# A change to a kernel

A Trainium2 kernel in Tile. Each change is traced through the code before it is run; then its result is given, and at the end why.

## The inputs

From the reference program:

~~~python
D_MODEL = 1024
BATCH = 1
SEQ = 256
DEPTH = 2
HEAD_DIM = 64
MOBA_HEADS = 8
SB_HEADS = 8
MOBA_WIDTH = MOBA_HEADS * HEAD_DIM
SB_WIDTH = SB_HEADS * HEAD_DIM
ATTN_IN = 3 * (MOBA_WIDTH + SB_WIDTH)
ATTN_OUT = MOBA_WIDTH + SB_WIDTH
MOBA_BLOCK = 256
MOBA_TOPK = 3
MOBA_Q_CHUNK = 32
SB_Q_BLOCK = 128
ROPE_THETA = 500000.0
ROPE_DIMS = HEAD_DIM // 4
GDN_HEADS = 8
GDN_HEAD_DIM = 128
GDN_WIDTH = GDN_HEADS * GDN_HEAD_DIM
GDN_IN = 4 * GDN_WIDTH + 2 * GDN_HEADS
GDN_CONV = 4
GDN_CHUNK = 64
FFN_HIDDEN = -(-8 * D_MODEL // (3 * 256)) * 256
N_EVEN = (DEPTH + 1) // 2
N_ODD = DEPTH // 2
EPS = 1e-6
CTX_LEN = 256
GRID_W = 64
D_FF = 2816
N_MOD = 9
D_MIX = 1024
F_GROUPS = 4
F_GROUP_DIM = 64
F_W = F_GROUPS * F_GROUP_DIM
CONV_HEADS = 4
CONV_HEAD_DIM = 64
CONV_W = CONV_HEADS * CONV_HEAD_DIM
CONV_K = 3
MLA_HEADS = 8
QK_NOPE = 64
QK_ROPE = 32
V_DIM = 64
Q_LORA = 384
KV_LORA = 256
MLA_OUT = MLA_HEADS * V_DIM
ROPE_BASE = 10000.0
AXIS_ROPE = QK_ROPE // 2
Q_BLOCK = 128
def setup_inputs(seed=0):
    out = dict(first_inputs(seed))
    for name, value in second_inputs(seed + 1).items():
        if name != "x":
            out[name + "_2"] = value
    return out
def setup_inputs(seed=0):
    import zlib
    import numpy as np
    out = dict(_drawn_inputs(seed))
    spreads = {}
    factors = {'norm_mix_g': 2.749,
     'gdn_norm_g': 4.95,
     'ctx_2': 3.817,
     'ffn1_norm_2': 8.0,
     'mix_norm_2': 5.676,
     'q_norm_2': 38.927,
     'kv_norm_2': 41.057,
     'ffn2_norm_2': 42.153,
     'final_norm_2': 8.129}
    for name, (base, spread) in spreads.items():
        noise = np.random.default_rng([zlib.crc32(name.encode()), seed]).standard_normal(out[name].shape)
        drawn = base * np.exp(spread * noise) if base else spread * noise
        out[name] = jnp.asarray(drawn.astype(out[name].dtype))
    for name, factor in factors.items():
        out[name] = (out[name] * factor).astype(out[name].dtype)
    return out
~~~

## The kernel

This version passes the check below. Parts that the changes do not touch are left out, as marked.

~~~python
import math
from contextlib import ExitStack
import numpy as np
import concourse.bass as bass
import concourse.tile as tile
from concourse import mybir
F32 = mybir.dt.float32
F32R = mybir.dt.float32r
I32 = mybir.dt.int32
AF = mybir.ActivationFunctionType
OP = mybir.AluOpType
AX = mybir.AxisListType
T = 256
D = 1024
KT = D // 128
FT = 2816 // 128
EPS = 1e-6
THIRDS = [(0, 8), (8, 15), (15, 22)]
UNIT = 1024
NEG = -1.0e30
LOG_SET = "natural_log_exp_and_others"
SILU_SET = "silu_and_others"
ATTN_SCALE = 96.0 ** -0.5
def _mods(name, l, ch):
    return [("mod", (name, l, ch, m), [(name + "_t", l, ch * 1024 + m * 128, 0, 1024)]) for m in range(KT)]
def _cols(key, name, l, c0, w=128, kts=KT):
    return ("mat", key, [(name, l, kt * 128, c0, w) for kt in range(kts)])
def _rows(key, name, l, m, k0, k1):
    return ("mat", key, [(name, l, k * 128, m * 128, 128) for k in range(k0, k1)])
def _place(units, mods, room):
    room = [room(i, u[1]) for i, u in enumerate(units)]
    out, k, c, total = [], 0, 0.0, sum(room)
    for u, w in zip(units, room):
        out.append(u)
        c += w
        while k < len(mods) and c * len(mods) >= (k + 1 - 1e-6) * total:
            out.append(mods[k])
            k += 1
    assert k == len(mods)
    return out
def _ffn_room(a, b):
    return lambda i, key: (1.0 if key[1] == "o" else 0.5) if a <= i < b else 0.0
def _ffn_units(key, win, wout, l):
    u = []
    for t, (j0, j1) in enumerate(THIRDS):
        for j in range(j0, j1):
            u.append(_cols((key, "g", j), win, l, j * 128))
            u.append(_cols((key, "u", j), win, l, 2816 + j * 128))
        for m in range(KT):
            u.append(_rows((key, "o", t, m), wout, l, m, j0, j1))
    return u
# ... lines 52 to 68 left out
    def A(l, *chs):
        return sum([_mods("ada_w", l, c) for c in chs], [])
    def B(l, *chs):
        return sum([_mods("w_mod_2", l, c) for c in chs], [])
# ... lines 73 to 84 left out
    rows = [("rows", ("ada_w", 0, 0, kt), [("ada_w", 0, kt * 128, 0, 1024)]) for kt in range(KT)]
# ... lines 86 to 105 left out
PLAN = plan()
WIDTH = [sum(b[4] for b in x[2]) for x in PLAN]
OFFS = np.concatenate([[0], np.cumsum([w * 128 for w in WIDTH])]).tolist()
WTOTAL = OFFS[-1]
def pack_weights(inp):
# ... lines 111 to 118 left out
    arr["w_kr"] = np.tile(inp["w_in_2"][:, :, 1664:1696], (1, 1, 4))
# ... lines 120 to 134 left out
def _vec(v):
    return np.ascontiguousarray(v.reshape(-1, 128).T)
COLS = {}
def _col_plan():
    o = 0
    for name, n in (("norm_mix_g", 16), ("norm_ffn_g", 16), ("ada_b", 96), ("final_norm_g", 8),
                    ("gdn_conv", 96), ("gdn_norm_g", 1), ("a_log", 1), ("dt", 1), ("c", 8),
                    ("b_mod_2", 144), ("ffn1_norm_2", 16), ("mix_norm_2", 16), ("ffn2_norm_2", 16),
                    ("final_norm_2", 8), ("conv_w_2", 12), ("q_norm_2", 6), ("kv_norm_2", 4),
                    ("inv_freq", 1)):
        COLS[name] = (o, n)
        o += n
    return o
NCOL = _col_plan()
def pack_cols(i):
    def pad(v):
        p = np.zeros((128, 1), np.float32)
        p[:v.size, 0] = v
        return p
    def lay(v):
        return np.concatenate([_vec(v[l]) for l in range(v.shape[0])], axis=1)
    conv1 = i["gdn_conv_w"][0].reshape(4, 24, 128).transpose(2, 1, 0).reshape(128, 96)
    conv2 = i["conv_w_2"].reshape(2, 3, 2, 128).transpose(3, 0, 2, 1).reshape(128, 12)
    inv = np.float32(500000.0) ** (-np.arange(8, dtype=np.float32) * np.float32(2.0) / np.float32(16.0))
# ... lines 159 to 169 left out
def constants():
# ... lines 171 to 184 left out
    st = np.where(p[:, None] < p[None, :], 0.0, NEG)
# ... lines 186 to 215 left out
    for g in range(2):
        s = slice(64 * g, 64 * g + 64)
        dd[s, 64 * g:64 * g + 64] = np.cos(ad) / 128.0
        dd[s, 128 + 64 * g:128 + 64 * g + 64] = np.sin(ad) / 128.0
    c["dft_d"] = dd
    f = np.float32
    row, col = (n // 64).astype(f), (n % 64).astype(f)
    inv = f(1.0) / (f(10000.0) ** (np.arange(0, 16, 2, dtype=f) / f(16.0)))
    ang = np.stack([row[:, None] * inv, col[:, None] * inv], 1).astype(f)
    ang = ang[:, np.array([0, 0, 1, 1]), :].reshape(256, 32).T
    c["rope2"] = np.concatenate([np.tile(np.cos(ang), (4, 1)), np.tile(np.sin(ang), (4, 1))], 1)
    return {k: np.ascontiguousarray(v.astype(np.float32)) for k, v in c.items()}
CONST = constants()
CONST_GROUPS = (("ident", "triu", "half", "rot1"),
                ("tril", "trimid", "upper", "m_causal", "m_sb", "m_lev"),
                ("rot2", "dft_n", "dft_d", "rope2"))
class Unit:
    def __init__(self, hi, lo):
        self.hi, self.lo = hi, lo
PHASES = {
    "attn": {"h": (512, 8), "qz": (512, 6), "v": (512, 4), "u": (256, 4), "og": (512, 8), "pz": (768, 3),
             "sm": (512, 2), "e": (768, 1), "pt": (768, 1), "tab": (512, 1), "t": (256, 2)},
    "ffn1": {"hb": (KT * 520, 1), "t": (256, 2), "s": (256, 4), "hid": (512, 11), "cnd": (1024, 2), "junk": (1024, 1)},
    "ffn2": {"h": (512, 16), "t": (256, 4), "s": (512, 2), "hid": (512, 18), "cnd": (1024, 2), "junk": (1024, 1)},
    "gdn": {"h": (512, 8), "t": (256, 2), "qk": (512, 5), "v": (256, 5), "at": (384, 4), "lt": (384, 4),
            "vb": (256, 4), "dec": (384, 2), "kb": (256, 1), "m": (512, 2), "dt": (512, 3), "d": (512, 2),
            "y": (512, 2), "uu": (512, 2), "os": (512, 4)},
    "mix": {"h": (512, 18), "t": (256, 2), "raw": (512, 6), "tmp": (512, 5), "o": (512, 8), "pt": (512, 4), "ru": (256, 1)},
}
LEAD = 2
AHEAD = 2
TAIL = 3
class Builder:
    RAW, SPL = 9, 5
    LOOK, LOOKS = 12, 3
    def __init__(self, tc, es, a):
        self.tc, self.nc, self.a = tc, tc.nc, a
        def pool(name, bufs=1, **k):
            return es.enter_context(tc.tile_pool(name=name, bufs=bufs, **k))
# ... lines 255 to 259 left out
        self.sm = pool("small", 8)
        self.pp = pool("psum", space=bass.MemoryType.PSUM)
        self.pos = self.pd = self.ps = 0
        self.raw, self.spl = {}, {}
# ... lines 264 to 268 left out
    def phase(self, name):
        if self.pes is not None:
            self.pes.close()
        self.pes = ExitStack()
        if name:
            self.tags = PHASES[name]
            self.wp = self.pes.enter_context(self.tc.tile_pool(name=name, bufs=1, reuse_waits="tile"))
    def named(self, tag):
        self.nt += 1
        return f"{tag}_{self.nt}"
    def t(self, tag, n=None, dt=F32):
        pool, (c, b) = (self.ep, self.early[tag]) if tag in self.early else (self.wp, self.tags[tag])
        return pool.tile([128, n or c], dt, name=self.named(tag), tag=tag, bufs=b)
    def col(self, n):
        return self.sm.tile([128, n], F32, name=self.named("s"), tag="s")
    def keep(self, n, name):
        return self.cp.tile([128, n], F32, name=name)
    def nrm(self, tag, n, bufs):
        return self.np_.tile([128, n], F32, name=self.named(tag), tag=tag, bufs=bufs)
    def psum(self, tag, bufs):
        return self.pp.tile([128, 512], F32, name=self.named("p" + tag), tag=tag, bufs=bufs)
    def mm(self):
        return self.psum("mm", 3)
    def ax(self):
        return self.psum("ax", 4)
    def pump(self, look=LOOK):
        nc = self.nc
        while self.pd < min(len(PLAN), self.pos + look):
            n, i = WIDTH[self.pd], self.pd
            t = self.rp.tile([128, UNIT], F32, name=f"r{i}", tag="raw")
# ... lines 299 to 302 left out
        while i < self.pd and ahead < self.LOOKS:
            if PLAN[i][0] == "mat":
                ahead += 1
                if i >= self.ps:
                    n = WIDTH[i]
                    r = self.raw.pop(i)
                    h = self.sp.tile([128, UNIT], F32R, name=f"h{i}", tag="wh")
                    lo = self.sp.tile([128, UNIT], F32R, name=f"l{i}", tag="wl")
# ... lines 311 to 315 left out
    def get(self, key):
        if key in self.taken:
            return self.taken.pop(key)
        mods = self.passed(len(PLAN))
        i = self.pos
        assert PLAN[i][1] == key, (PLAN[i][1], key)
        self.pump()
        self.pos += 1
        self.modulate(mods)
        return self.spl.pop(i)
    def ahead(self, key):
        u = self.get(key)
        self.flush()
        self.taken[key] = u
    def passed(self, n):
        out, end = [], min(len(PLAN), self.pos + n)
        while self.pos < end and PLAN[self.pos][0] != "mat":
            self.pump()
            out.append((PLAN[self.pos], self.raw.pop(self.pos)))
            self.pos += 1
        return out
    def modulate(self, mods):
        for (kind, key, _), r in mods:
            (self.mod_unit if kind == "mod" else self.mod_rows)(key, r)
    def flush(self, n=len(PLAN)):
        self.modulate(self.passed(n))
    def mm3(self, out, u, j, ah, al, start, stop, w=128):
        nc = self.nc
        wh, wl = u.hi[:, j * w:j * w + w], u.lo[:, j * w:j * w + w]
        nc.tensor.matmul(out, wh, ah, start=start, stop=False)
        nc.tensor.matmul(out, wh, al, start=False, stop=False)
        nc.tensor.matmul(out, wl, ah, start=False, stop=stop)
    def mmt(self, out, ah, al, u, j, start, stop, w=512):
        nc = self.nc
        wh, wl = u.hi[:, j * w:j * w + w], u.lo[:, j * w:j * w + w]
        nc.tensor.matmul(out, ah, wh, start=start, stop=False)
        nc.tensor.matmul(out, ah, wl, start=False, stop=False)
        nc.tensor.matmul(out, al, wh, start=False, stop=stop)
    def gemm(self, u, h, c0, c1, p=None):
        p = self.mm()[:, :c1 - c0] if p is None else p
        k = len(h)
        for j, (ah, al) in enumerate(h):
            self.mm3(p, u, j, ah[:, c0:c1], al[:, c0:c1], j == 0, j == k - 1)
        return p
    def lead(self, units, h, c0, c1):
        ps = [(self.ax if i % 2 else self.mm)()[:, :c1 - c0] for i in range(len(units))]
        k = len(h)
        for j, (ah, al) in enumerate(h):
            for u, p in zip(units, ps):
                self.mm3(p, u, j, ah[:, c0:c1], al[:, c0:c1], j == 0, j == k - 1)
        return ps
    def pair(self, tag, n):
        if n <= T:
            t = self.t(tag, 512, F32R)
            return t[:, :n], t[:, T:T + n]
        return self.t(tag, 512, F32R)[:, :n], self.t(tag, 512, F32R)[:, :n]
    def split(self, src, hi, lo):
        self.nc.scalar.copy(hi, src)
        self.nc.vector.tensor_tensor(lo, src, hi.bitcast(F32), op=OP.subtract)
        return hi, lo
    def table(self, name):
        if name == self.table_set:
            return
        p = self.nc.scalar.preload_act_table_set(name)
        for i in self.table_users:
            self.after(p, i)
        self.table_set, self.table_load, self.table_users = name, p, []
    def after(self, i, j):
        self.tc.add_manual_dep(i.ins, j.ins.name, mybir.DependencyInfo(
            mybir.DependencyClass.NoSync, mybir.DependencyReason.DATA), reason="table order")
    def act(self, out, src, func, **k):
        self.table(LOG_SET if func in (AF.Exp, AF.Ln) else SILU_SET)
        i = self.nc.scalar.activation(out, src, func, **k)
        self.after(i, self.table_load)
        self.table_users.append(i)
    def condition(self, n, t):
        src = self.a["cond"][n:n + 1, :]
        self.nc.scalar.dma_start(t, bass.AP(tensor=src.tensor, offset=src.offset, ap=[[0, 128], [1, D]]))
        self.act(t, t, AF.Silu)
        return t
    def spread_row(self, p, row):
        self.nc.tensor.matmul(p, self.ones[0:1, :], row, start=True, stop=True)
    def conditions(self):
        self.conds[1:] = [self.condition(n, self.t("cnd")) for n in (1, 2)]
    def mod_unit(self, key, r):
# ... lines 401 to 410 left out
        if key[:3] == ("ada_w", 0, 1):
            o, g = COLS["ada_b"][0] + KT + m, COLS["norm_mix_g"][0] + m
            nc.vector.scalar_tensor_tensor(self.scale0[:, m:m + 1], t[:, m:m + 1], self.bias1[:, m:m + 1],
                                           self.cols[:, g:g + 1], op0=OP.add, op1=OP.mult)
        elif m == KT - 1:
            o, _ = COLS["ada_b" if ns == 1 else "b_mod_2"]
            nch = 6 if ns == 1 else 9
            b = self.cols[:, o + (l * nch + ch) * 8:o + (l * nch + ch) * 8 + 8]
            for s in range(ns):
                v = t[:, 8 * s:8 * s + 8]
# ... lines 421 to 423 left out
    def mod_rows(self, key, r):
        nc = self.nc
        kt = key[3]
        if kt == 0:
            self.pmod = self.ax()
        p = self.pmod
        for g in range(4):
            nc.tensor.matmul(p[32 * g:32 * g + 32, :256], self.cond0[:, kt, :], r[:, 256 * g:256 * g + 256],
                             start=kt == 0, stop=kt == KT - 1)
        if kt < KT - 1:
            return
        e, q = self.t("u"), self.ax()
        nc.scalar.copy(e, p[:, :256])
        for h in range(2):
            nc.tensor.transpose(q[:, 128 * h:128 * h + 128], e[:, 128 * h:128 * h + 128], self.ident)
        v = q[:, :256].rearrange("p (h g q) -> p g h q", h=2, g=4)
        t = self.mod[key[:3]] = self.keep(KT, "mod_first")
        o = COLS["ada_b"][0]
        nc.vector.tensor_tensor(t.rearrange("p (g h) -> p g h", h=2), v[:, :, :, 0],
                                self.cols[:, o:o + KT].rearrange("p (g h) -> p g h", h=2), op=OP.add)
    def gain(self, name, l, gname, ch):
        t = self.mod[name, l, ch]
        o = COLS[gname][0] + 8 * l
        ns = 1 if name == "ada_w" else 2
        r = self.keep(8 * ns, f"gain_{name}_{l}_{ch}")
        for s in range(ns):
            self.nc.vector.scalar_tensor_tensor(r[:, 8 * s:8 * s + 8], t[:, 8 * s:8 * s + 8], 1.0,
                                                self.cols[:, o:o + 8], op0=OP.add, op1=OP.mult)
        return r
    def rsq(self, ss, inv, eps=EPS):
        nc = self.nc
        r, y, a = self.nrm("r", T, 3), self.nrm("y", T, 2), self.nrm("a", T, 2)
        self.act(y, ss, AF.Ln, scale=inv, bias=self.eps[eps])
        self.act(y, y, AF.Exp, scale=-0.5)
        nc.scalar.activation(r, y, AF.Copy, scale=-0.5 * inv)
        nc.vector.tensor_tensor(a, y, y, op=OP.mult)
        nc.vector.scalar_tensor_tensor(a, ss, eps / inv, a, op0=OP.add, op1=OP.mult)
        nc.vector.scalar_tensor_tensor(r, a, -3.0 / inv, r, op0=OP.add, op1=OP.mult)
        return r
    def stats(self, total=KT, gains=None, tensor=False):
        return {"tensor": tensor, "gains": gains, "acc": None, "first": {}, "n": {}, "total": total, "p": {}}
    def push(self, st, src, c0, c1):
        nc, tot = self.nc, st["total"]
        s = self.nrm("sq", 512, 2)
        nc.scalar.activation(s[:, c0:c1], src[:, c0:c1], AF.Square)
        if st["gains"] is not None:
            o = st["gains"] + st["n"].get(0, 0)
            nc.scalar.activation(s[:, T:], src[:, :T], AF.Square, scale=self.cols[:, o:o + 1])
            c0, c1 = 0, 2 * T
        if st["tensor"]:
            n = st["n"][0] = st["n"].get(0, 0) + 1
            if n == 1:
                st["p"][0] = self.psum("nm", 1)[:, :T]
            nc.tensor.matmul(st["p"][0], self.ones, s[:, :T], start=n == 1, stop=n == tot)
            return
        c = slice(c0, c1)
        for g in range(c0 // T, c1 // T):
            n = st["n"][g] = st["n"].get(g, 0) + 1
            if n == 1:
                st["first"][g] = s
        if 1 < n < tot:
            if st["acc"] is None:
                st["acc"] = self.nrm("acc", 512, 1)
            a = st["acc"][:, c]
            e = nc.gpsimd if n < tot - 1 else nc.vector
            e.tensor_tensor(a, st["first"][c0 // T][:, c] if n == 2 else a, s[:, c], op=OP.add)
        if n == tot:
            for g in range(c0 // T, c1 // T):
                p = st["p"][g] = (self.ax() if g else self.psum("nm", 1))[:, :T]
                cg = slice(g * T, g * T + T)
                if tot > 1:
                    a = st["acc"] if tot > 2 else st["first"][g]
                    nc.tensor.matmul(p, self.ones, a[:, cg], start=True, stop=False)
                nc.tensor.matmul(p, self.ones, s[:, cg], start=tot == 1, stop=True)
    def enter(self, st, ns, A, B, lead):
        if callable(st):
            return st(lead)
        h = [self.pair("h", ns * T) for _ in range(KT)]
        rs = [self.rsq(st["p"][s], 1.0 / D) for s in range(ns)]
        for s in range(ns):
            self.enter_stream(rs[s], s, A, B, h)
            lead(h, s)
        return h
    def enter_raw(self, st, A, B):
        nc = self.nc
        t = self.t("hb", dt=F32R).rearrange("p (k e c) -> p k e c", k=KT, e=2)
        for i in range(2):
            self.split(B[:, :KT], t[:, :, 0, T + i], t[:, :, 1, T + i])
        for k in range(KT):
            hi, lo, a, x = t[:, k, 0, :T], t[:, k, 1, :T], A[:, k:k + 1], self.x[k][:, :T]
            nc.scalar.activation(hi, x, AF.Copy, scale=a)
            nc.vector.scalar_tensor_tensor(lo, x, a, hi.bitcast(F32), op0=OP.mult, op1=OP.subtract)
        return self.rsq(st["p"][0], 1.0 / D), [(t[:, k, 0, :T + 2], t[:, k, 1, :T + 2]) for k in range(KT)]
    def enter_stream(self, r, s, A, B, h):
        nc = self.nc
        c = slice(s * T, s * T + T)
        for k in range(KT):
            t = self.t("t")
            a, b = A[:, 8 * s + k:8 * s + k + 1], B[:, 8 * s + k:8 * s + k + 1]
            nc.vector.scalar_tensor_tensor(t, self.x[k][:, c], a, r, op0=OP.mult, op1=OP.mult)
            nc.scalar.activation(h[k][0][:, c], t, AF.Identity, bias=b)
            nc.vector.scalar_tensor_tensor(h[k][1][:, c], t, b, h[k][0][:, c].bitcast(F32),
                                           op0=OP.add, op1=OP.subtract)
    def resid(self, m, p, c0, c1, gate):
        for s in range(c0 // T, c1 // T):
            v = self.x[m][:, s * T:s * T + T]
            self.nc.vector.scalar_tensor_tensor(v, p[:, s * T - c0:s * T + T - c0],
                                                gate[:, 8 * s + m:8 * s + m + 1], v, op0=OP.mult, op1=OP.add)
    def project_out(self, units, src, ns, gate, st, tail=True):
        n = ns * T
        lead = KT - TAIL if ns > 1 and tail else KT
# ... lines 535 to 547 left out
    def ffn(self, key, st, ns, A, B, gate, more, before_last=None, conds=True):
# ... lines 549 to 551 left out
        def act_raw(j, pg, pu):
            g, s, b = self.t("s"), self.t("s"), self.col(2)
            for i, (p, v) in enumerate(((pg, g), (pu, s))):
                nc.scalar.copy(b[:, i:i + 1], p[:, T:T + 1])
                nc.vector.tensor_tensor(v, p[:, :T], r, op=OP.mult)
            self.act(g, g, AF.Silu, bias=b[:, 0:1])
            nc.vector.scalar_tensor_tensor(s, s, b[:, 1:2], g, op0=OP.add, op1=OP.mult)
            hid[j] = self.split(s, *self.pair("hid", T))
        def act(j, pg, pu, c0, c1):
            if ns == 1:
                return act_raw(j, pg, pu)
            s = self.t("s")
            self.act(s[:, :c1 - c0], pg, AF.Silu)
            nc.vector.tensor_tensor(s[:, :c1 - c0], s[:, :c1 - c0], pu, op=OP.mult)
            if j not in hid:
                hid[j] = self.pair("hid", n)
            self.split(s[:, :c1 - c0], hid[j][0][:, c0:c1], hid[j][1][:, c0:c1])
        def lead(h, s):
            if not us:
                for j in range(LEAD):
                    us[j] = (self.get((key, "g", j)), self.get((key, "u", j)))
            ps = self.lead([u for j in range(LEAD) for u in us[j]], h, s * T, s * T + w)
            for j in range(LEAD):
                pg, pu = ps[2 * j:2 * j + 2]
                c = (s * T, s * T + T)
                act(j, pg, pu, *c)
# ... lines 578 to 624 left out
    def vproj(self, key, h):
# ... lines 626 to 639 left out
        return out
    def headsplit(self, src):
        z = self.t("qz")
        self.nc.scalar.activation(z[:, :T], src, AF.Copy, scale=self.c0["half"][:, 0:1])
        self.nc.vector.tensor_scalar(z[:, T:], src, self.c0["half"][:, 1:2], None, op0=OP.mult)
        return z
    def av(self, pt, v, hp):
        nc = self.nc
        o = self.ax()
        for a in range(2):
            r = o[64 * a:64 * a + 64, :]
            h = slice((2 * hp + a) * 64, (2 * hp + a) * 64 + 64)
            nc.tensor.matmul(r[:, 0:128], v[0][:, h], pt[:, a, 0:128], start=True, stop=True)
            nc.tensor.matmul(r[:, 128:256], v[0][:, h], pt[:, a, 128:256], start=True, stop=False)
            nc.tensor.matmul(r[:, 128:256], v[1][:, h], pt[:, a, 256:384], start=False, stop=True)
        return self.split(o[:, :T], *self.pair("og", T))
    def moba_proj(self, h):
# ... lines 657 to 677 left out
        return qz, ks, self.vproj("va", h)
    def softmax_rows(self, s, na, scale, P):
        nc = self.nc
        mx, tot = self.col(na), self.col(na)
        nc.vector.tensor_reduce(mx, s, axis=AX.X, op=OP.max)
        nc.vector.tensor_scalar(mx, mx, -scale, None, op0=OP.mult)
        for a in range(na):
            self.act(P[:, a], s[:, a], AF.Exp, scale=scale, bias=mx[:, a:a + 1],
                                 accum_out=tot[:, a:a + 1])
        nc.vector.reciprocal(tot, tot)
        for a in range(na):
            nc.vector.tensor_scalar(P[:, a], P[:, a], tot[:, a:a + 1], None, op0=OP.mult)
    def moba_scores(self, qkv, hp):
        nc = self.nc
        qz, ks, v = qkv
        P = self.t("pz").rearrange("p (a k) -> p a k", a=2)
# ... lines 694 to 703 left out
        return P
    def moba_values(self, qkv, hp, P):
        nc = self.nc
        pt = self.t("pt").rearrange("p (a k) -> p a k", a=2)
        for a in range(2):
            p = self.ax()
            for i in range(3):
                nc.tensor.transpose(p[:, i * 128:i * 128 + 128], P[:, a, i * 128:i * 128 + 128], self.ident)
            (nc.scalar.copy if a else nc.vector.tensor_copy)(pt[:, a], p[:, :384])
        return self.av(pt, qkv[2], hp)
    def sb_proj(self, h):
        nc = self.nc
        qz, ks = [], []
        for m in range(4):
            pq = self.gemm(self.get(("qb", m)), h, 0, T)
            pk = self.gemm(self.get(("kb", m)), h, 0, T)
            qz.append(self.headsplit(pq))
            kk = self.x[4 + m][:, T:]
            nc.scalar.copy(kk, pk)
            ks.append(kk)
        return qz, ks, self.vproj("vb", h)
    def sb_scores(self, qkv, hp):
        nc = self.nc
        qz, ks, v = qkv
# ... lines 728 to 735 left out
        self.act(e, e, AF.Exp, scale=-1.0)
# ... lines 737 to 739 left out
    def sb_weights(self, z, e):
        nc = self.nc
        tl = self.c["tril"]
        for a in range(2):
            c = self.ax()
            nc.tensor.matmul(c[:, 0:128], tl, e[:, a, 0:128], start=True, stop=True)
            nc.tensor.matmul(c[:, 128:256], tl, e[:, a, 128:256], start=True, stop=False)
            nc.tensor.matmul(c[:, 128:256], self.ones, e[:, a, 256:384], start=False, stop=True)
            nc.tensor.matmul(c[:, 256:384], tl, e[:, a, 256:384], start=True, stop=True)
            nc.vector.tensor_tensor(z[:, a], z[:, a], c[:, :384], op=OP.subtract)
        self.act(z, z, AF.Exp)
    def scale(self, r, A):
        for k, x in enumerate(self.x):
            self.nc.vector.scalar_tensor_tensor(x[:, T:], x[:, :T], A[:, k:k + 1], r, op0=OP.mult, op1=OP.mult)
    def shift(self, B):
        h = [self.pair("h", T) for _ in range(KT)]
        for k, (hi, lo) in enumerate(h):
            t, b = self.x[k][:, T:], B[:, k:k + 1]
            self.nc.scalar.activation(hi, t, AF.Identity, bias=b)
            self.nc.vector.scalar_tensor_tensor(lo, t, b, hi.bitcast(F32), op0=OP.add, op1=OP.subtract)
        return h
    def attention(self, B, gate):
# ... lines 762 to 770 left out
        for i in range(6):
# ... lines 772 to 775 left out
            if i > 1:
                ob.append(self.av(ze[i - 2][0], qb[2], i - 2))
        new = self.stats()
        for s, o in ((0, oa), (1, ob)):
            for m in range(0, 8, 2):
                u = self.get(("ao", s, m))
                for i in range(2):
# ... lines 783 to 786 left out
                    if s:
                        self.push(new, self.x[m + i], 0, T)
        return new
    def gdn_gates(self, h):
        nc = self.nc
        p = self.gemm(self.get(("ab",)), h, 0, T)
        z, e, g = self.t("vb"), self.t("vb"), self.t("vb")
        dt, al = COLS["dt"][0], COLS["a_log"][0]
        na = self.keep(1, "neg_a")
        self.act(na, self.cols[:, al:al + 1], AF.Exp)
        nc.vector.tensor_scalar(na, na, -1.0, None, op0=OP.mult)
        a, b = slice(0, 32), slice(32, 64)
        nc.vector.tensor_scalar(z[a], p[a], self.cols[a, dt:dt + 1], None, op0=OP.add)
        nc.scalar.activation(e[a], z[a], AF.Abs)
        self.act(e[a], e[a], AF.Exp, scale=-1.0)
        self.act(e[a], e[a], AF.Ln, bias=1.0)
        nc.vector.scalar_tensor_tensor(e[a], z[a], 0.0, e[a], op0=OP.max, op1=OP.add)
        nc.vector.tensor_scalar(g[a], e[a], na[a], None, op0=OP.mult)
        self.act(e[b], p[b], AF.Exp, scale=-1.0)
        nc.vector.tensor_scalar(e[b], e[b], 1.0, None, op0=OP.add)
        nc.vector.reciprocal(g[b], e[b])
        q = self.ax()
        for tt in range(2):
            nc.tensor.transpose(q[:, 64 * tt:64 * tt + 64], g[0:64, 128 * tt:128 * tt + 128], self.ident[0:64, 0:64])
        gb = self.keep(128, "gb")
        nc.scalar.copy(gb, q[:, :128])
        self.gb = gb
        c = self.ax()
        for tt in range(2):
            nc.tensor.matmul(c[:, 8 * tt:8 * tt + 8], self.c["trimid"], gb[:, 64 * tt:64 * tt + 8],
                             start=True, stop=True)
        self.gc = self.keep(16, "gc")
        nc.vector.tensor_copy(self.gc, c[:, :16])
    def conv4(self, y, p, i):
        nc = self.nc
        o = COLS["gdn_conv"][0] + 4 * i
        w = [self.cols[:, o + j:o + j + 1] for j in range(4)]
        nc.scalar.activation(y, p, AF.Copy, scale=w[3])
        for sft in (1, 2, 3):
            nc.vector.scalar_tensor_tensor(y[:, sft:], p[:, :T - sft], w[3 - sft], y[:, sft:],
                                           op0=OP.mult, op1=OP.add)
    def gdn_proj(self, heads, h, out):
        for hd in heads:
            qk, v = self.t("qk"), self.t("v")
            for i, s in enumerate("qkv"):
                p = self.gemm(self.get((s, hd)), h, 0, T)
                self.conv4(qk[:, i * T:i * T + T] if i < 2 else v, p, 8 * i + hd)
                if i == 1:
                    self.act(qk, qk, AF.Silu)
                if i == 2:
                    self.act(v, v, AF.Silu)
                yield
            out.append((qk, v))
    def gdn_norm(self, qkv):
        nc = self.nc
        for qk, v in qkv:
            st = self.stats(1)
            self.push(st, qk, 0, 512)
            rq, rk = self.rsq(st["p"][0], 1.0), self.rsq(st["p"][1], 1.0)
            nc.vector.scalar_tensor_tensor(qk[:, :T], qk[:, :T], 128.0 ** -0.5, rq, op0=OP.mult, op1=OP.mult)
            nc.vector.tensor_tensor(qk[:, T:], qk[:, T:], rk, op=OP.mult)
    def bcol(self, i):
        return self.gb[:, i:i + 1].to_broadcast([128, 128])
    def gdn_mats(self, hd, qk, v):
        nc = self.nc
        c = self.c
        at, lt = self.t("at"), self.t("lt")
        p = self.ax()
        nc.tensor.matmul(p[:, 0:128], self.bcol(hd), c["trimid"], start=True, stop=True)
        nc.tensor.matmul(p[:, 128:256], self.bcol(hd), c["upper"], start=True, stop=False)
        nc.tensor.matmul(p[:, 128:256], self.bcol(64 + hd), self.triu, start=False, stop=True)
        nc.tensor.matmul(p[:, 256:384], self.bcol(64 + hd), c["trimid"], start=True, stop=True)
        dec, kb = self.t("dec"), self.t("kb")
        nc.vector.tensor_scalar(dec[:, 0:256], p[:, 0:256], self.gc[:, hd:hd + 1], 0.0,
                                op0=OP.subtract, op1=OP.min)
        nc.vector.tensor_scalar(dec[:, 256:384], p[:, 256:384], self.gc[:, 8 + hd:9 + hd], 0.0,
                                op0=OP.subtract, op1=OP.min)
        self.act(dec, dec, AF.Exp)
        d = dec.rearrange("p (b t) -> p b t", b=3)[:, 0::2, :]
        nc.gpsimd.tensor_tensor(d, d, self.triu[:, None, :].to_broadcast([128, 2, 128]), op=OP.mult)
        b = self.ax()
        for tt in range(2):
            nc.tensor.matmul(b[:, 128 * tt:128 * tt + 128], self.bcol(64 * tt + 32 + hd), self.ident,
                             start=True, stop=True)
        nc.vector.tensor_tensor(kb, qk[:, T:], b[:, :T], op=OP.mult)
        for dst, rhs in ((lt, kb), (at, qk[:, :T])):
            g = self.ax()
            nc.tensor.matmul(g[:, 0:256], qk[:, T:T + 128], rhs, start=True, stop=True)
            nc.tensor.matmul(g[:, 256:384], qk[:, T + 128:], rhs[:, 128:], start=True, stop=True)
            nc.vector.tensor_tensor(dst, g[:, :384], dec, op=OP.mult)
        pv = self.ax()
        vb = self.t("vb")
        for tt in range(2):
            s = slice(128 * tt, 128 * tt + 128)
            nc.tensor.transpose(pv[:, s], v[:, s], self.ident)
        for tt in range(2):
            s = slice(128 * tt, 128 * tt + 128)
            nc.scalar.activation(vb[:, s], pv[:, s], AF.Copy, scale=self.gb[:, 64 * tt + 32 + hd:64 * tt + 33 + hd])
        return at, lt, vb
    def gdn_inverse(self, lts, dt):
        nc = self.nc
        lev = self.c["m_lev"]
        def masked(n, pair):
            m = self.t("m")
            mv = m.rearrange("p (h b t) -> p h b t", h=2, b=2)
            for a in range(2):
                nc.gpsimd.tensor_tensor(mv[:, a], pair[a].rearrange("p (b t) -> p b t", b=3)[:, 0::2, :],
                                        lev[:, None, n * 128:n * 128 + 128].to_broadcast([128, 2, 128]), op=OP.mult)
            return m
        def tr(src):
            p = self.ax()
            for i in range(4):
                nc.tensor.transpose(p[:, i * 128:i * 128 + 128], src[:, i * 128:i * 128 + 128], self.ident)
            t = self.t("d")
            nc.scalar.copy(t, p)
            return t
        def prod(a, b):
            p = self.ax()
            for i in range(4):
                s = slice(i * 128, i * 128 + 128)
                nc.tensor.matmul(p[:, s], a[:, s], b[:, s], start=True, stop=True)
            return p
        G = range(len(lts))
# ... lines 910 to 919 left out
        for n in range(1, 7):
            y = {}
            for g in G:
                p = prod(masked(n, lts[g]), d[g])
                y[g] = self.t("y")
                nc.scalar.copy(y[g], p)
            yield
            for g in G:
                q = prod(y[g], dt[g])
                dn = self.t("dt")
                nc.vector.tensor_tensor(dn, dt[g], q, op=OP.subtract)
                dt[g] = dn
            if n < 6:
                for g in G:
                    d[g] = tr(dt[g])
            yield
    def gdn_read(self, mats, dt):
        nc = self.nc
        G = range(len(mats) // 2)
        uv, out = {}, []
        for g in G:
            p = self.ax()
            for a in range(2):
                nc.tensor.matmul(p[:, 128 * a:128 * a + 128], dt[g][:, 256 * a:256 * a + 128],
                                 mats[2 * g + a][2][:, 0:128], start=True, stop=True)
            uv[g] = self.t("uu").rearrange("p (a b e) -> p a b e", a=2, b=2)
            nc.scalar.copy(uv[g][:, :, 0, :], p[:, :256].rearrange("p (a e) -> p a e", a=2))
        for g in G:
            p = self.ax()
            for a in range(2):
                s = slice(128 * a, 128 * a + 128)
                nc.tensor.matmul(p[:, s], mats[2 * g + a][1][:, 128:256], uv[g][:, a, 0, :], start=True, stop=True)
            for a in range(2):
                v2 = mats[2 * g + a][2][:, 128:256]
                nc.vector.tensor_tensor(v2, v2, p[:, 128 * a:128 * a + 128], op=OP.subtract)
        for g in G:
            p = self.ax()
            for a in range(2):
                nc.tensor.matmul(p[:, 128 * a:128 * a + 128], dt[g][:, 256 * a + 128:256 * a + 256],
                                 mats[2 * g + a][2][:, 128:256], start=True, stop=True)
            nc.scalar.copy(uv[g][:, :, 1, :], p[:, :256].rearrange("p (a e) -> p a e", a=2))
        for g in G:
            o = self.ax()
            for a in range(2):
                f = 256 * a
                at, u = mats[2 * g + a][0], uv[g]
                nc.tensor.matmul(o[:, f:f + 128], u[:, a, 0, :], at[:, 0:128], start=True, stop=True)
                nc.tensor.matmul(o[:, f + 128:f + 256], u[:, a, 0, :], at[:, 128:256], start=True, stop=False)
                nc.tensor.matmul(o[:, f + 128:f + 256], u[:, a, 1, :], at[:, 256:384], start=False, stop=True)
            os = self.t("os")
            nc.scalar.copy(os, o)
            st = self.stats(1)
            self.push(st, os, 0, 512)
            w = COLS["gdn_norm_g"][0]
            for a in range(2):
                r = self.rsq(st["p"][a], 1.0 / 128)
                v = os[:, a * T:a * T + T]
                nc.vector.scalar_tensor_tensor(v, v, self.cols[:, w:w + 1], r, op0=OP.mult, op1=OP.mult)
                out.append(v)
        return out
    def gdn(self, st, A, B, gate):
        nc = self.nc
        h = self.enter(st, 1, A, B, lambda h, s: None)
        self.gdn_gates(h)
        new = self.stats()
        def zs():
            for hd in range(8):
                p = self.gemm(self.get(("z", hd)), h, 0, T)
                nc.scalar.copy(self.x[hd][:, T:], p)
                yield
        def gated(s):
            for hd, o in enumerate(os[s]):
                nc.gpsimd.tensor_tensor(o, o, self.x[4 * s + hd][:, T:], op=OP.mult)
            return [self.split(o, *self.pair("h", T)) for o in os[s]]
        def out(s, og):
            for m in range(KT):
                p = self.gemm(self.get(("go", s, m)), og, 0, T)
                self.resid(m, p, 0, T, gate())
                if s:
                    self.push(new, self.x[m], 0, T)
        def invert(mats):
            dt = {}
            return self.gdn_inverse([[mats[2 * g + a][1] for a in range(2)] for g in range(2)], dt), dt
        def together(*steps):
            steps = list(steps)
            while steps:
                for s in list(steps):
                    if next(s, steps) is steps:
                        steps.remove(s)
        qkv, os = ([], []), [None, None]
        together(self.gdn_proj(range(4), h, qkv[0]))
        self.gdn_norm(qkv[0])
        mats = [self.gdn_mats(hd, *qkv[0][hd]) for hd in range(4)]
        inv, dt = invert(mats)
        together(inv, self.gdn_proj(range(4, 8), h, qkv[1]))
        z = zs()
        os[0] = self.gdn_read(mats, dt)
        next(z)
        for t in qkv[1]:
            self.gdn_norm([t])
        next(z)
        mats = []
        for hd in range(4, 8):
            mats.append(self.gdn_mats(hd, *qkv[1][hd - 4]))
            next(z)
        inv, dt = invert(mats)
        together(inv, z)
        for hd in range(8):
            self.act(self.x[hd][:, T:], self.x[hd][:, T:], AF.Silu)
        os[1] = self.gdn_read(mats, dt)
        out(0, gated(0))
        out(1, gated(1))
        return new
    def mix(self, l, st, A, B, gate, ns):
# ... lines 1034 to 1037 left out
        def put(key, p, c0, c1):
            if key not in raw:
                raw[key] = self.t("raw")
            nc.scalar.copy(raw[key][:, c0:c1], p)
        def lead(h, s):
            if s == 0:
                for key in first:
                    us[key] = self.get(key)
            keys = [key for key in first if key[0] != "ql" or s < ns]
            cc = (s * T, s * T + T)
            for key, p in zip(keys, self.lead([us[key] for key in keys], h, *cc)):
                put(key, p, *cc)
        def normed(tiles, gname, cols):
            o = COLS[gname][0] + len(tiles) * l
            for s in range(cols // T):
                cc = slice(s * T, s * T + T)
                st = self.stats(len(tiles))
                for t in tiles:
                    self.push(st, t, s * T, s * T + T)
                r = self.rsq(st["p"][s], 1.0 / (128 * len(tiles)))
                for j, t in enumerate(tiles):
                    nc.vector.scalar_tensor_tensor(t[:, cc], t[:, cc], self.cols[:, o + j:o + j + 1], r,
                                                   op0=OP.mult, op1=OP.mult)
        h = self.enter(st, 2, A, B, lead)
# ... lines 1062 to 1073 left out
        K = []
        for i in (0, 2):
# ... lines 1076 to 1079 left out
            for j in range(2):
                a, b = self.t("h"), self.t("h")
                nc.scalar.copy(a[0:64], ps[j][0:64])
                nc.vector.tensor_copy(b[64:128], ps[j][64:128])
                nc.gpsimd.tensor_copy(a[64:128], kr[64:128])
# ... lines 1085 to 1089 left out
        V = []
# ... lines 1091 to 1100 left out
        src = [self.split(t[:, :no], *self.pair("h", no)) for t in o]
# ... lines 1102 to 1104 left out
    def fourier(self, l, h, ns):
# ... lines 1106 to 1114 left out
        for s in range(ns):
            P = []
# ... lines 1117 to 1136 left out
        gs, out = [], []
# ... lines 1138 to 1159 left out
    def rope2(self, t):
        nc = self.nc
        ps = self.ax()
        nc.tensor.matmul(ps[:, :T], self.c["rot2"], t[:, :T], start=True, stop=True)
        u = self.t("ru")
        tab = self.c["rope2"]
        nc.vector.tensor_tensor(u, ps[:, :T], tab[:, T:], op=OP.mult)
        nc.vector.tensor_tensor(t[:, :T], t[:, :T], tab[:, :T], op=OP.mult)
        nc.vector.tensor_tensor(t[:, :T], t[:, :T], u, op=OP.add)
    def latent(self, u, j, ql, no):
        ps = self.mm()
        for kt in range(3):
            self.mm3(ps[:, :no], u, 3 * j + kt, ql[kt][0], ql[kt][1], kt == 0, kt == 2)
        return ps[:, :no]
    def rotated(self, l, ql, no):
        u = self.get(("ur", l))
        out = []
        for r in range(2):
            q = self.t("raw")
            self.nc.scalar.copy(q[:, :no], self.latent(u, r, ql, no))
            out.append(q)
        for q in out:
            self.rope2(q)
        return out
# ... lines 1184 to 1196 left out
    def weights(self, q, k):
        s = self.mm()[:, :k.shape[-1]]
        self.nc.tensor.matmul(s, q, k, start=True, stop=True)
        P = self.t("tmp")[:, :k.shape[-1]]
        self.softmax_rows(s[:, None, :], 1, ATTN_SCALE, P[:, None, :])
        return P
    def turned(self, P):
        n = P.shape[-1]
        p = self.ax()[:, :n]
        for b in range(n // 128):
            self.nc.tensor.transpose(p[:, 128 * b:128 * b + 128], P[:, 128 * b:128 * b + 128], self.ident)
        pt = self.t("pt")[:, :n]
        self.nc.scalar.copy(pt, p)
        return pt
    def attend(self, queries, K, V, ns, out):
        nc = self.nc
        Q = {0: queries(0)}
# ... lines 1214 to 1235 left out
    def load_consts(self, i, tag):
        names = CONST_GROUPS[i]
        n = sum(CONST[x].shape[1] for x in names)
        t = self.cp.tile([128, n], F32, name=f"const{i}", tag=tag)
        self.nc.sync.dma_start(t, self.a[f"const{i}"])
        o, c = 0, {}
        for x in names:
            c[x] = t[:, o:o + CONST[x].shape[1]]
            o += CONST[x].shape[1]
        return c
    def scaled(self, r, gname):
        o = COLS[gname][0]
        for k in range(KT):
            v = self.x[k][:, :T]
            self.nc.vector.scalar_tensor_tensor(v, v, self.cols[:, o + k:o + k + 1], r, op0=OP.mult, op1=OP.mult)
            yield k, v
    def build(self):
        nc, a = self.nc, self.a
        self.cols = self.keep(NCOL, "cols")
        nc.sync.dma_start(self.cols, a["cols"])
        es1 = ExitStack()
        right = es1.enter_context(self.tc.tile_pool(name="cond", bufs=1, side="right"))
        self.phase("attn")
        self.ones = self.keep(128, "ones")
# ... lines 1260 to 1266 left out
        rows = [self.t("og")[0:1, :] for _ in range(2)]
# ... lines 1268 to 1271 left out
        for k in range(KT):
            t = self.xp.tile([128, 512], F32, name=f"x{k}")
# ... lines 1274 to 1276 left out
        self.conds = [right.tile([128, D], F32, name="cond"), None, None]
# ... lines 1278 to 1287 left out
        st = self.stats(tensor=True)
        for k in range(KT):
            self.push(st, self.x[k], 0, T)
        def mods(name, l, i, gname):
            self.flush()
            return self.gain(name, l, gname, i + 1), self.mod[name, l, i], lambda: self.mod[name, l, i + 2]
        first = {}
        def context():
            new = self.stats()
            for k in range(KT):
                nc.scalar.dma_start(self.x[k][:, T:], a["ctxT"][:, k])
                self.push(new, self.x[k], T, 512)
            self.early = {"h": (512, 16)}
            h = first["h"] = [self.pair("h", 512) for _ in range(KT)]
            self.early = {}
            first["mods"] = self.gain("w_mod_2", 0, "ffn1_norm_2", 1), self.mod["w_mod_2", 0, 0]
            self.enter_stream(self.rsq(new["p"][1], 1.0 / D), 1, *first["mods"], h)
        for l in range(2):
# ... lines 1306 to 1323 left out
            if l:
                self.ep = es2.enter_context(self.tc.tile_pool(name="early", bufs=1, side="right", reuse_waits="tile"))
# ... lines 1326 to 1329 left out
        def change(lead):
# ... lines 1331 to 1337 left out
            A, B = first["mods"]
# ... lines 1339 to 1373 left out
    def dump(self, name):
        pass
def body(tc, a):
    with ExitStack() as es:
        Builder(tc, es, a).build()
def arrays(inputs):
    inp = {k: np.asarray(v) for k, v in inputs.items()}
    r = {"w": pack_weights(inp), "cols": pack_cols(inp), "pos": np.ascontiguousarray(inp["positions"]).reshape(1, T),
         "cond": np.stack([inp["c"][0], inp["c_2"][0], inp["c_ctx_2"]])}
    for n, k in (("xT", "x"), ("ctxT", "ctx_2")):
        r[n] = np.ascontiguousarray(inp[k][0].T.reshape(KT, 128, T).transpose(1, 0, 2))
    for i, names in enumerate(CONST_GROUPS):
        r[f"const{i}"] = np.ascontiguousarray(np.concatenate([CONST[x] for x in names], axis=1))
    return r
def kernel(**inputs):
# ... lines 1389 to 1395 left out
    for name, v in data.items():
        a[name] = nc.dram_tensor(name, v.shape, _mybir.dt.from_np(v.dtype), kind="ExternalInput").ap()
    a["out"] = nc.dram_tensor("out", (128, KT, T), F32, kind="ExternalOutput").ap()
# ... lines 1399 to 1404 left out
~~~

## The check

Each version is built for the chip and then run in the instruction-level simulator with its race detector on. The run must end, and the outputs must be finite and agree with the reference within bounds. A version can fail by a data race, a semaphore race, a deadlock, NaN or inf, wrong values, a read of memory that it has not written, or a refusal by the build. The simulator fills memory that was never written with NaN and refuses most reads of bytes that still belong to an earlier tile. Tile gives a tile its slot at its first write; tiles of one tag take their slots in the order in which the code first writes them, while other ready work may be reordered; a deadlock over slots is found when the kernel is built.

## Change 1, to the kernel above

~~~diff
--- before.py
+++ after.py
@@ -837,14 +837,25 @@
                     self.act(v, v, AF.Silu)
                 yield
             out.append((qk, v))
+    def norms(self, rows, inv):
+        p = self.psum("nm", 1)[:, :T]
+        for g, v in enumerate(rows):
+            self.nc.tensor.matmul(p[32 * g:32 * g + 32], self.ones[:, :32], v, start=True, stop=True)
+        return self.rsq(p, inv)
+    def spread(self, r, gs):
+        p = self.ax()
+        for i, g in enumerate(gs):
+            row = slice(32 * g, 32 * g + 1)
+            self.nc.tensor.matmul(p[:, i * T:i * T + T], self.ones[row], r[row], start=True, stop=True)
+        return p
+    def squares(self, src):
+        s = self.nrm("sq", 512, 2)
+        self.nc.scalar.activation(s, src, AF.Square)
+        return [s[:, :T], s[:, T:]]
     def gdn_norm(self, qkv):
-        nc = self.nc
-        for qk, v in qkv:
-            st = self.stats(1)
-            self.push(st, qk, 0, 512)
-            rq, rk = self.rsq(st["p"][0], 1.0), self.rsq(st["p"][1], 1.0)
-            nc.vector.scalar_tensor_tensor(qk[:, :T], qk[:, :T], 128.0 ** -0.5, rq, op0=OP.mult, op1=OP.mult)
-            nc.vector.tensor_tensor(qk[:, T:], qk[:, T:], rk, op=OP.mult)
+        r = self.norms(sum([self.squares(qk) for qk, _ in qkv], []), 1.0)
+        for i, (qk, _) in enumerate(qkv):
+            self.nc.vector.tensor_tensor(qk, qk, self.spread(r, (2 * i, 2 * i + 1)), op=OP.mult)
     def bcol(self, i):
         return self.gb[:, i:i + 1].to_broadcast([128, 128])
     def gdn_mats(self, hd, qk, v):
@@ -869,11 +880,11 @@
             nc.tensor.matmul(b[:, 128 * tt:128 * tt + 128], self.bcol(64 * tt + 32 + hd), self.ident,
                              start=True, stop=True)
         nc.vector.tensor_tensor(kb, qk[:, T:], b[:, :T], op=OP.mult)
-        for dst, rhs in ((lt, kb), (at, qk[:, :T])):
+        for dst, rhs, scale in ((lt, kb, 1.0), (at, qk[:, :T], 128.0 ** -0.5)):
             g = self.ax()
             nc.tensor.matmul(g[:, 0:256], qk[:, T:T + 128], rhs, start=True, stop=True)
             nc.tensor.matmul(g[:, 256:384], qk[:, T + 128:], rhs[:, 128:], start=True, stop=True)
-            nc.vector.tensor_tensor(dst, g[:, :384], dec, op=OP.mult)
+            nc.vector.scalar_tensor_tensor(dst, g[:, :384], scale, dec, op0=OP.mult, op1=OP.mult)
         pv = self.ax()
         vb = self.t("vb")
         for tt in range(2):
@@ -936,7 +947,7 @@
     def gdn_read(self, mats, dt):
         nc = self.nc
         G = range(len(mats) // 2)
-        uv, out = {}, []
+        uv, os, out = {}, [], []
         for g in G:
             p = self.ax()
             for a in range(2):
@@ -966,16 +977,14 @@
                 nc.tensor.matmul(o[:, f:f + 128], u[:, a, 0, :], at[:, 0:128], start=True, stop=True)
                 nc.tensor.matmul(o[:, f + 128:f + 256], u[:, a, 0, :], at[:, 128:256], start=True, stop=False)
                 nc.tensor.matmul(o[:, f + 128:f + 256], u[:, a, 1, :], at[:, 256:384], start=False, stop=True)
-            os = self.t("os")
-            nc.scalar.copy(os, o)
-            st = self.stats(1)
-            self.push(st, os, 0, 512)
-            w = COLS["gdn_norm_g"][0]
-            for a in range(2):
-                r = self.rsq(st["p"][a], 1.0 / 128)
-                v = os[:, a * T:a * T + T]
-                nc.vector.scalar_tensor_tensor(v, v, self.cols[:, w:w + 1], r, op0=OP.mult, op1=OP.mult)
-                out.append(v)
+            os.append(self.t("os"))
+            nc.scalar.copy(os[g], o)
+        r = self.norms(sum([self.squares(v) for v in os], []), 1.0 / 128)
+        w = COLS["gdn_norm_g"][0]
+        for g, v in enumerate(os):
+            nc.vector.scalar_tensor_tensor(v, v, self.cols[:, w:w + 1], self.spread(r, (2 * g, 2 * g + 1)),
+                                           op0=OP.mult, op1=OP.mult)
+            out += [v[:, :T], v[:, T:]]
         return out
     def gdn(self, st, A, B, gate):
         nc = self.nc
@@ -1008,15 +1017,16 @@
                         steps.remove(s)
         qkv, os = ([], []), [None, None]
         together(self.gdn_proj(range(4), h, qkv[0]))
-        self.gdn_norm(qkv[0])
+        for i in (0, 2):
+            self.gdn_norm(qkv[0][i:i + 2])
         mats = [self.gdn_mats(hd, *qkv[0][hd]) for hd in range(4)]
         inv, dt = invert(mats)
         together(inv, self.gdn_proj(range(4, 8), h, qkv[1]))
         z = zs()
         os[0] = self.gdn_read(mats, dt)
         next(z)
-        for t in qkv[1]:
-            self.gdn_norm([t])
+        for i in (0, 2):
+            self.gdn_norm(qkv[1][i:i + 2])
         next(z)
         mats = []
         for hd in range(4, 8):
~~~

### Trace

1. The diff, hunk by hunk.
- Hunk 1 adds `norms` (PSUM tag "nm", 1 buffer, four 32-partition outputs, one `rsq`), `spread` (PSUM tag "ax", K=1 matmuls from rows `32*g` of `self.ones` and `r`) and `squares` (tag "sq", 2 buffers, 512 columns). `gdn_norm` is rewritten for two heads per call and loses the factor `128.0 ** -0.5`.
- Hunk 2, `gdn_mats`: the factor moves into a `scalar_tensor_tensor` that writes `at`; `lt` gets 1.0.
- Hunk 3, `gdn_read`: `os` becomes a list.
- Hunk 4, `gdn_read`: both "os" tiles are copied first, then one `norms` and one `spread` per tile.
- Hunk 5, `gdn`: `gdn_norm` is called on slices `[0:2]` and `[2:4]` of both halves.

2. `squares` and the two "sq" slots. Can they run out? Each call to `gdn_norm` or `gdn_read` makes two tiles, since the slice holds two heads and `G` is `range(2)`. Both are written over all 512 columns by `activation(s, src, AF.Square)`. Both are read only by the matmuls in `norms`. The next call's first square needs a slot that the g=0,1 matmuls free. Those matmuls need the "nm" bank, which the previous `rsq` frees after its reads of `ss`. That `rsq` depends on nothing later, so no cycle forms.

3. `norms`, run by hand. `rows` has four entries: q², k² of the first head, then q², k² of the second.
- g=0 writes `p[0:32]`, g=1 `p[32:64]`, g=2 `p[64:96]`, g=3 `p[96:128]`, each 256 fp32 columns, 1 KiB of the bank.
- `lhsT` is `self.ones[:, :32]`, K=128 and M=32. Every one of the 32 output partitions holds the column sum over 128 partitions.
- Do the four `start=True` flags disturb each other? The Trainium skill, PSUM — Partial Sum Buffer, states that such a matmul clears bits only in the quadrants it writes, and never the data. Each group is a single matmul in its own quadrant.
- All four read SBUF from partition 0, so they share one row tile and differ only in column tile.
- All 128 partitions of `p[:, :T]` are written before `rsq` reads them. Every caller passes four rows, so no quadrant is left unwritten.

4. `rsq` on the packed tile. It works elementwise on [128, 256]. Row 0 of `r` is 1/|q| of the first head, row 32 its 1/|k|, rows 64 and 96 the same for the second head. One "r" tile of three is taken per call, where the old code took two per head. Its ScalarE and VectorE reads of one bank are ordered by Tile as two different engines.

5. `spread`, operands. For `gs = (0, 1)`:
- i=0: `lhsT = ones[0:1]` of shape [1,128], `rhs = r[0:1]` of shape [1,256], output `p[:, 0:256]`.
- i=1: `ones[32:33]`, `r[32:33]`, output `p[:, 256:512]`.

For `gs = (2, 3)` the rows are 64 and 96. Both operands of each matmul start on the same partition, at 0, 32, 64 or 96, which are the allowed tile positions. `self.ones` has 128 partitions and is read whole by `push`; the line that fills it is among those left out of `build`. The output is 128 partitions by 256 columns, inside the limit of 512. The values are right: the left half is the q factor and the right half the k factor, matching `qk[:, :T]` and `qk[:, T:]`.

6. `spread`, the bank. Do the two matmuls meet in PSUM?
- `p = self.ax()` is one [128, 512] fp32 tile: 2048 bytes per partition, exactly one bank. Bytes 0 to 1023 go to i=0 and bytes 1024 to 2047 to i=1. Both write all four quadrants.
- The row tile follows the start partition of `lhsT` and `rhs`. So i=0 runs in row tile 0 and i=1 in row tile 32; in the second call they are 64 and 96.
- The Trainium skill, TensorE: Matmul & The Clock Gate, states that small-K matmuls sliced at different 32-partition starts run concurrently, starting about 4 ns apart. They start and end in program order, but they overlap in between.
- The Trainium skill, PSUM — Partial Sum Buffer, states that different row tiles may not access one bank at the same time and that software must order them. Two such writes into one bank and quadrant raised the collision error at four or more columns. Different addresses in the bank still collide.
- What orders them here? They are adjacent on TensorE and both wait on the same `r`. Their byte ranges are disjoint, so there is no data dependency. Tile gives two TensorE instructions queue order only, which does not suffice across row tiles. No semaphore, `after` or separate tile stands between them.

The two writes into one bank from different row tiles are unordered. This is first met at `self.spread(r, (0, 1))` in `self.gdn_norm(qkv[0][0:2])`.

7. Does the passing code contradict this? `spread_row` uses `self.ones[0:1, :]`, row tile 0 only. The transposes in `gdn_gates` both read `g[0:64]`. `mod_rows` varies the column tile. None of the printed lines puts two row tiles into one bank, so the pattern is new.

8. The consumer in `gdn_norm`. `tensor_tensor(qk, qk, spread)` has one PSUM input and shapes [128, 512] on all sides. Both halves of `p` are written before the read, and the read frees the "ax" slot at once. Legal.

9. The moved factor. In the printed code `qk[:, :T]` is read only as `rhs` for `at`. The product is linear in q, so `(g * scale) * dec` equals the old value up to rounding. `kb` and both `lhsT` use the k half, which was never scaled. The new instruction has `g` in PSUM, `dec` in SBUF and an immediate scalar, 384 columns each. This closes.

10. `gdn_read`. Two "os" tiles per call and four in all, against `"os": (512, 4)`, the same count as before. `os[g]` is written by `nc.scalar.copy(os[g], o)` before `squares` reads it. The rows come in the order (g=0,a=0), (0,1), (1,0), (1,1), and `spread(r, (2g, 2g+1))` returns them to the matching halves. `out` keeps its old order of heads. The `scalar_tensor_tensor` has SBUF data and pointer scalar on partition 0 and one PSUM tensor. The values hold, but these two `spread` calls repeat the pattern of step 6.

11. Removed blocks and space. The removed `push` took one "ax" tile for g=1 and the "nm" bank; no later code waited on those. No tag or buffer count grows. `Square` went through `nc.scalar.activation` directly before as well, so the table order is unchanged.

12. Weighing. Shapes, values, slots and first writes close. The one fault is in `spread`: two K=1 matmuls from row tiles 0 and 32 (then 64 and 96) write one "ax" bank with only queue order between them, in all twelve calls. Wrong sums would only follow from it. A refusal at build time for this pattern is possible, but no printed line shows such a check. The forecast is a PSUM bank conflict reported as a data race at the first `gdn_norm`.

Verdict before the run: it fails with a data race (chance of passing: 22 in 100).

### Result

The version failed with a data race.

~~~text
PsumBankConflict: PSUM bank conflict (core 0): PE WRITE(pax_426_4894) and the earlier PE WRITE(pax_426_4894) both use PSUM bank 7, partitions 0-31, and nothing orders them: the earlier instruction is PE instruction #2852 and engine PE is only synchronized with PE instructions through #2817. PSUM collision: two Tensor Engine matmuls from different row tiles (stationary operands at SBUF partitions 0 and 32, tiling mode 32x128) write the same PSUM bank quadrant (partitions 0-127 and 0-127) without ordering. The PE array runs different row tiles of one tiling mode concurrently; on trn2 this is NRT error 1004 (PSUM_COLLISION) at 4 or more fp32 columns per matmul and silently wrong sums at 1-2 columns.
Prior Instruction I-4895 :  PE Matmult wait:S[DVE_49]>=560 out=[dt.float32@pax_426_4894_set:[[512, 128], [1, 256]]] in=[dt.float32@r_423_4884_set:[[256, 1], [1, 256]], dt.float32@ones_84_set:[[128, 1], [1, 128]]] start_tensor_calc=True stop_tensor_calc=True tile_size=(32, 128) tile_position=(0, 0) 
Current Instruction I-4896 :  PE Matmult out=[dt.float32@pax_426_4894_set+256:[[512, 128], [1, 256]]] in=[dt.float32@r_423_4884_set+8192:[[256, 1], [1, 256]], dt.float32@ones_84_set+4096:[[128, 1], [1, 128]]] start_tensor_calc=True stop_tensor_calc=True tile_size=(32, 128) tile_position=(32, 0)  update:S[PE_49]+=5
~~~

## Trying a fix

Step 6 found this fault: matmuls #4895 and #4896 are its i=0 and i=1 in `spread`, at tile_position (0, 0) and (32, 0), both writing bank 7 of pax_426_4894. A repair must put both in one row tile; a 128-partition selector does so and keeps the single bank.

~~~diff
--- before.py
+++ after.py
@@ -846,6 +846,6 @@
         p = self.ax()
         for i, g in enumerate(gs):
-            row = slice(32 * g, 32 * g + 1)
-            self.nc.tensor.matmul(p[:, i * T:i * T + T], self.ones[row], r[row], start=True, stop=True)
+            row = self.ident[:, 32 * g:32 * g + 1].to_broadcast([128, 128])
+            self.nc.tensor.matmul(p[:, i * T:i * T + T], row, r, start=True, stop=True)
         return p
     def squares(self, src):
~~~

Both operands now cover 128 partitions, so every `spread` matmul uses the whole array's rows and queue order suffices. Column `32 * g` of `ident` is one-hot, so each output row is `r[32 * g]`. All rows of `r` are written and should be finite, so the zeros add nothing. `bcol` already uses such a broadcast as `lhsT`. No tile is added. A fault later in the run, hidden so far, is the remaining risk, and looks small. Chance of passing: 90 in 100.

The patched version passed the check.

The pass confirms that with both operands on all 128 partitions the pair in `spread` no longer conflicts; the patched version was not run on a chip. It cures the fault for the `gdn_read` calls too. The try's "must" is too strict: one row tile is one repair, and a separate PSUM tile for each row tile, or a semaphore wait between the two matmuls, would also keep them apart. That `ident` is one-hot rests on a left-out line, borne out by its use in the transposes. "#4895 and #4896" are I-4895 and I-4896 in the message.

## Why change 1 failed

The rule that decides is in the Trainium skill, PSUM — Partial Sum Buffer: different row tiles may not write one bank at once, disjoint columns included, and software must order them. A chip would be harmed: the skill reports error 1004 from 4 columns up, and these matmuls have 256. Before the change, `push` summed with `self.ones` over all 128 partitions, one row tile, with "nm" and "ax" outputs in separate banks.

The trace in hindsight. Step 6 decided it. The count in step 12, "in all twelve calls", holds: `gdn_norm` runs four times and `gdn_read` twice, each with two `spread` calls, 8 + 4 = 12.

Step 5 rested on the left-out line that fills `self.ones`; step 7 covered printed lines only. The result settles step 12's doubt: the build accepted the pattern, and the simulator stopped at the first pair. The repeat in `gdn_read` (step 10) was not reached in the failing run; the patched version's `spread` removes it too.

To carry over. When a change adds small-K matmuls whose operands are sliced at different 32-partition starts, check whether their outputs fall in one PSUM tile of one bank and share a quadrant: disjoint columns and TensorE queue order do not keep different row tiles of one tiling mode apart.
